# A change to a kernel

A Trainium2 kernel in raw Bass. Each change is traced through the code before it is run; then its result is given, and at the end why.

## The inputs

From the reference program:

~~~python
D_MODEL = 1024
BATCH = 1
SEQ = 512
DEPTH = 1
SG_WIDTH = 512
SG_GROUPS = 8
SG_GROUP_DIM = SG_WIDTH // SG_GROUPS
CHUNK = 128
CV_WIDTH = 512
CV_KERNEL = 31
SB_HEADS = 8
SB_HEAD_DIM = 64
SB_WIDTH = SB_HEADS * SB_HEAD_DIM
Q_BLOCK = 128
N_BRANCH = 3
D_FF = 2816
FFN_KERNEL = 3
IN_COLS = 2 * SG_WIDTH + 2 * CV_WIDTH + 3 * SB_WIDTH + N_BRANCH * D_MODEL
EPS = 1e-6
D_RNN = 1024
N_RNN_BLOCKS = 8
RNN_BLOCK = D_RNN // N_RNN_BLOCKS
CONV_WIDTH = 4
LRU_C = 8.0
HEAD_DIM = 64
N_Q_HEADS = 16
N_KV_HEADS = 4
Q_PER_KV = N_Q_HEADS // N_KV_HEADS
D_ATTN = N_Q_HEADS * HEAD_DIM
D_KV = N_KV_HEADS * HEAD_DIM
WINDOW = 128
BLOCK = 128
ROPE_DIM = HEAD_DIM // 4
ROPE_THETA = 500000.0
NORM_EPS = 1e-6
OFF_RNN_X = 0
OFF_RNN_G = OFF_RNN_X + D_RNN
OFF_Q = OFF_RNN_G + D_RNN
OFF_K = OFF_Q + D_ATTN
OFF_V = OFF_K + D_KV
OFF_ATTN_G = OFF_V + D_KV
OFF_MERGE_R = OFF_ATTN_G + D_ATTN
OFF_MERGE_A = OFF_MERGE_R + D_MODEL
D_IN = OFF_MERGE_A + D_MODEL
_drawn_inputs = setup_inputs
def setup_inputs(seed=0):
    out = dict(first_inputs(seed))
    for name, value in second_inputs(seed + 1).items():
        if name != "x":
            out[name + "_2"] = value
    return out
def setup_inputs(seed=0):
    import zlib
    import numpy as np
    out = dict(_drawn_inputs(seed))
    spreads = {}
    factors = {'sg_ln_g': 4.952,
     'sg_ln_b': 4.713,
     'cv_ln_g': 2.93,
     'cv_ln_b': 3.515,
     'q_norm_g': 7.554,
     'k_norm_g': 7.9,
     'norm_g_2': 8.0,
     'conv_b_2': 5.558,
     'lru_b_a_2': 42.343,
     'lru_b_x_2': 35.286,
     'attn_sinks_2': 38.72,
     'final_norm_g_2': 8.086}
    for name, (base, spread) in spreads.items():
        noise = np.random.default_rng([zlib.crc32(name.encode()), seed]).standard_normal(out[name].shape)
        drawn = base * np.exp(spread * noise) if base else spread * noise
        out[name] = __import__('jax').numpy.asarray(drawn.astype(out[name].dtype))
    for name, factor in factors.items():
        out[name] = (out[name] * factor).astype(out[name].dtype)
    return out
~~~

## The kernel

This version passes the check below. Parts that the changes do not touch are left out, as marked.

~~~python
import math
from contextlib import ExitStack
import concourse.bass as bass
from concourse import mybir
F32 = mybir.dt.float32
F32R = mybir.dt.float32r
ALU = mybir.AluOpType
ACT = mybir.ActivationFunctionType
AX = mybir.AxisListType
P = 128
SEQ = 512
TT = SEQ // P
D = 1024
KD = D // P
# ... lines 15 to 19 left out
DH = 64
D_FF = 2816
NF = D_FF // P
# ... lines 23 to 26 left out
KVH = 4
# ... lines 28 to 36 left out
U_C = U_B + 12
U_D = U_C + 36
U_E = U_D + 8
U_F = U_E + 2 * NF
U_G = U_F + NF
U_GA = U_G + 12
U_GR = U_GA + 8
U_H = U_GR + 16
# ... lines 45 to 52 left out
DR_F = DR_E + 2 * NF
DR_G = DR_F + KD
DR_GA = DR_G + 12
DR_GR = DR_GA + 8
DR_H = DR_GR + 16
# ... lines 58 to 80 left out
S_ATT = 140
# ... lines 82 to 94 left out
def program(nc, x, ln1_g, w_in, b_gate, sg_ln_g, sg_ln_b, sg_w, sg_b, w_a_out, cv_w, cv_b, cv_ln_g,
# ... lines 96 to 100 left out
    def at(name, shape, dt, kb):
        size = 4 * math.prod(shape[1:])
        assert base + int(kb * 1024) + size <= 229344, name
        return nc.alloc_sbuf_tensor_at(name, shape, dt, offset=base + int(kb * 1024))
    with ExitStack() as ctx:
# ... lines 106 to 108 left out
        XH = at("XH", [P, KD, SEQ], F32R, 48)
        XL = at("XL", [P, KD, SEQ], F32R, 64)
# ... lines 111 to 117 left out
        RBC = at("RBC", [P, SEQ], F32, 86)
        SGB = at("SGB", [P, KW, P], F32, 88)
        SMALL = at("SMALL", [P, 256], F32, 90)
# ... lines 121 to 126 left out
        QK = at("QK", [P, 2, TT, W], F32, 96)
        MERG = at("MERG", [P, KD, SEQ], F32, 96)
        XCM = at("XCM", [P, KD, SEQ], F32, 112)
        QKT = at("QKT", [P, 2, KW, SEQ], F32, 112)
        VATT = at("VATT", [P, TT, W], F32, 128)
        VSG = at("VSG", [P, TT, W], F32, 136)
        TG1 = at("TG1", [P, SEQ], F32, 144)
        CPAD = at("CPAD", [P, KW, 544], F32, 146)
        CACC = at("CACC", [P, KW, SEQ], F32, 155)
        UU = at("UU", [P, KW, SEQ], F32, 163)
        ATT = at("ATT", [P, KW, SEQ], F32, 171)
# ... lines 138 to 148 left out
        TMPY = at("TMPY", [P, SEQ], F32, 203)
        X1 = at("X1", [P, KD, SEQ], F32, 112)
# ... lines 151 to 157 left out
        YA = at("YA", [P, KD, SEQ], F32, 96)
        Q2 = at("Q2", [P, TT, D], F32, 128)
        YR = at("YR", [P, KD, SEQ], F32, 128)
        KDUP = at("KDUP", [P, TT, KVH, 2 * DH], F32, 144)
        LRUW = at("LRUW", [P, 2 * KD, P], F32, 144)
# ... lines 163 to 186 stand in the diff
        XSCR = nc.dram_tensor("x_channel_major", [P, KD * SEQ], F32, kind="Internal").ap()
        def sem(name):
            return ctx.enter_context(nc.semaphore(name))
        landed = [sem("landed0"), sem("landed1")]
# ... lines 191 to 196 stand in the diff
        ss_clear = sem("ss_clear")
        hi_done, lo_done = sem("hi_done"), sem("lo_done")
        unit_done = sem("unit_done")
        drained = sem("drained")
# ... lines 201 to 226 left out
        rope_ready, rt_t, q2t_ready = sem("rope_ready"), sem("rt_t"), sem("q2t_ready")
        ya_silu = sem("ya_silu")
        uc_first, uc_ready, bd_done = sem("uc_first"), sem("uc_ready"), sem("bd_done")
        gate_ri, tanh_ready, a_exp, a_sq = sem("gate_ri"), sem("tanh_ready"), sem("a_exp"), sem("a_sq")
# ... lines 231 to 240 stand in the diff
        quad_done, down_done, out_done = sem("quad_done"), sem("down_done"), sem("out_done")
        x2t_t, x2t_ready, fin_sq, fin_ms, fin_sd, fin_ready = (
# ... lines 243 to 257 left out
        def rows(w, r0, nr, c0, ncol):
            return w[0, r0 * P:(r0 + nr) * P, c0:c0 + ncol].rearrange("(k p) c -> p k c", p=P)
        def transfers():
# ... lines 261 to 277 left out
            for half in range(2):
                yield rows(w_down, NF - 4, 4, half * 512, 512)
            for c0 in (IN2_Q, IN2_Q + 512, IN2_KV):
                for r0 in (0, 4):
                    yield rows(w_in_2, r0, 4, c0, 512)
            for m in range(4):
                yield rows(w_in_2, 0, 8, IN2_GA + m * 256, 256)
            for m in range(4):
# ... lines 286 to 294 stand in the diff
        block = ctx.enter_context(nc.Block())
        @block.sync
        def _(sp):
            xt = x.rearrange("o (t p) d -> p (o t) d", p=P)
            for t in range(TT):
                sp.dma_start(XTOK[:, t, :], xt[:, t, :]).then_inc(x_in[t], 16)
            for p, src in enumerate(transfers()):
# ... lines 302 to 318 left out
                if p == U_C // 2 + 6:
                    sp.wait_ge(xscr_out, 16)
                    sp.wait_ge(sc_done, HEADS)
                    sp.dma_start(X1[:].rearrange("p k s -> p (k s)"), XSCR).then_inc(xres_in, 16)
                if p == U_GR // 2 + 1:
                    sp.wait_ge(q2t_ready, KD + KVH)
                    sp.dma_start(LRUW[:, 0:KD, :], lru_w_a_2[0].rearrange("n c d -> c n d"))\
# ... lines 326 to 331 stand in the diff
            for t in range(TT):
                sp.wait_ge(fin_ready, t + 1)
                sp.dma_start(out.rearrange("o (t p) d -> p (o t) d", p=P)[:, t, :], XT2[:, t, :])\
                  .then_inc(stored, 16)
            sp.wait_ge(stored, 16 * TT)
        @block.gpsimd
        def _(pool):
# ... lines 339 to 373 left out
            pool.memset(AM[:, 1:3, :], 0.0).then_inc(gchain, 1)
            n += 2
            pool.wait_ge(gchain, n)
            pool.affine_select(out=AM[:, 1, :], in_=AM[:, 1, :], compare_op=ALU.is_gt, fill=-BIG,
                               base=0, pattern=[[1, P]], channel_multiplier=-1).then_inc(consts, 1)
            pool.affine_select(out=AM[:, 2, :], in_=AM[:, 2, :], compare_op=ALU.is_ge, fill=-BIG,
# ... lines 380 to 402 stand in the diff
                n, r = src.shape[0], c
                assert r // P == (r + n - 1) // P
                act.dma_start(ROWS[r % P:r % P + n, r // P, :], src).then_inc(vec_in, 16)
# ... lines 406 to 429 left out
            def link(ins):
                nonlocal ns
                ins.then_inc(schain, 1)
                ns += 1
                act.wait_ge(schain, ns)
            def hi(n, i=0):
                act.wait_ge(landed[n // 2 % 2], 16 * (n // 4 + 1) + 16 * i)
                if n >= 4:
                    act.wait_ge(unit_done, n - 3 + 4 * i)
                act.activation(ring(WH, n), staged(n), ACT.Copy).then_inc(hi_done, 1)
# ... lines 440 to 512 left out
            for b in range(3):
                if b == 0:
                    act.wait_ge(tg_used, 8)
                    act.wait_ge(av_done, HEADS)
                    src = UU
                elif b == 1:
                    act.wait_ge(att_read, HEADS)
                    src = ATT
# ... lines 521 to 622 left out
            for m in range(KD):
                hi(U_GA + m + 4)
                act.wait_ge(rt_t, m + 1 + max(0, m - 4))
                act.activation(Q2T[:, m, :], PS[:, 4 + m % 2, :], ACT.Copy).then_inc(q2t_ready, 1)
                if m >= 4:
                    act.wait_ge(rt_t, 2 * m - 2)
                    act.activation(K2T[:, m - 4, P:], PS[:, 6 + m % 2, :], ACT.Copy)\
# ... lines 630 to 638 stand in the diff
                        act.activation(buf[:, par, idx, :], buf[:, par, idx, :], ACT.Exp,
                                       bias=SMALL[:, c0 + 4 + j:c0 + 5 + j],
                                       accum_out=SMALL[:, c0 + 12 + j:c0 + 13 + j])\
# ... lines 642 to 651 stand in the diff
            def first_tap(c):
                act.wait_ge(drained, DR_GR + 4 * (c // 2) + c % 2 + 1)
                if c >= 2:
                    act.wait_ge(iu_ready, c - 1)
                    act.wait_ge(bsq_ready, c - 1)
                act.activation(UC[c % 2][:], UP2[:, c % 2, 4:516], ACT.Identity,
                               scale=col(V_CW2 + 3 * KD + c), bias=col(V_CB2 + c))\
                   .then_inc(uc_first, 1)
# ... lines 660 to 667 left out
            def rec_exp(c):
                act.wait_ge(gate_ri, 2 * c + 2)
                act.activation(YR[:, c, :], RR[c % 2][:], ACT.Exp,
                               scale=SMALL[:, S_NSP8 + c:S_NSP8 + c + 1]).then_inc(a_exp, 1)
                act.activation(RR[c % 2][:], RR[c % 2][:], ACT.Tanh,
                               scale=SMALL[:, S_SP8 + c:S_SP8 + c + 1]).then_inc(tanh_ready, 1)
            def rec_root(c):
# ... lines 675 to 738 stand in the diff
                               .rearrange("p b c -> p (b c)"), ACT.Copy).then_inc(x2t_ready, 1)
            for i in range(4):
                hi(U_O + i + 4)
# ... lines 742 to 754 left out
        def _(dve):
            nv = 0
            def link(ins):
                nonlocal nv
                ins.then_inc(vchain, 1)
                nv += 1
                dve.wait_ge(vchain, nv)
            def lo(n, i=0):
                dve.wait_ge(hi_done, n + 1 + 4 * i)
                dve.tensor_tensor(ring(WL, n), staged(n), ring(WH, n).bitcast(F32), ALU.subtract)\
                   .then_inc(lo_done, 1)
# ... lines 766 to 798 left out
            for n in range(U_A, U_B + 4):
# ... lines 800 to 805 left out
                if n >= 4:
                    if t == 0:
                        dve.wait_ge(unit_done, U_A + 4 * j + 4)
                    dst = (QK[:, 0, t, :], QK[:, 1, t, :], VSG[:, t, :], VATT[:, t, :])[j]
# ... lines 810 to 857 left out
            def taps(k):
                nonlocal taps_done
                for _ in range(k):
# ... lines 861 to 869 left out
                    else:
                        dve.wait_ge(c_tap, taps_done - 1)
                        ins = dve.scalar_tensor_tensor(
# ... lines 873 to 886 left out
            for i in range(12):
                dve.wait_ge(unit_done, U_B + i + 1)
                if i in (0, 1, 4, 5):
                    c = i % 4 + (2 if i >= 4 else 0)
                    dst = CPAD[:, c, 32:]
# ... lines 892 to 949 left out
            for b in range(3):
                for q in range(2):
                    for r in range(6):
# ... lines 953 to 997 left out
                        if b == 1 and q == 1 and r == 3:
                            for c in range(KW):
                                dve.wait_ge(c_sq, c + 1)
                                if c:
                                    dve.wait_ge(c_ssum, c)
                                    ins = dve.tensor_tensor(TG0[:], TG0[:], TG1[:], ALU.add)
# ... lines 1004 to 1132 left out
            for v, nh in ((Q2[:].rearrange("p t (h d) -> p t h d", d=DH), 16),
# ... lines 1134 to 1144 left out
                link(dve.tensor_tensor(r_[3], a, sin, ALU.mult))
                dve.tensor_tensor(a, r_[0], r_[1], ALU.subtract).then_inc(rope_ready, 1)
                dve.tensor_tensor(b2, r_[2], r_[3], ALU.add).then_inc(rope_ready, 1)
            dve.wait_ge(rope_ready, 4)
            dve.tensor_copy(KDUP[:, :, :, DH:], KDUP[:, :, :, 0:DH]).then_inc(rope_ready, 1)
            for m in range(KD):
# ... lines 1151 to 1191 stand in the diff
                    ins = dve.scalar_tensor_tensor(
                        UC[c % 2][:], UP2[:, c % 2, 1 + j:1 + j + SEQ], col(V_CW2 + KD * j + c),
                        UC[c % 2][:], ALU.mult, ALU.add)
                    if j:
                        link(ins)
                    else:
                        ins.then_inc(uc_ready, 1)
            def rec_square(c):
                dve.wait_ge(a_sq, c + 1)
                dve.wait_ge(tanh_ready, c + 1)
                dve.scalar_tensor_tensor(RR[c % 2][:], UC[c % 2][:], 1.0, RR[c % 2][:], ALU.add,
                                         ALU.mult).then_inc(bsq_ready, 1)
            def rec_scan(c):
                dve.wait_ge(bsqrt, c + 1)
                dve.wait_ge(iu_ready, c + 1)
# ... lines 1207 to 1295 stand in the diff
            for t in range(TT):
                dve.wait_ge(x2t_ready, t + 1)
                v = XT2[:, t, 0:512]
                dve.tensor_tensor(v, PS[:, t, :], v, ALU.add).then_inc(drained, 1)
# ... lines 1300 to 1313 left out
        def _(pe):
            def mm(out_, lhsT, rhs, start, stop):
                return pe.matmul(out_, lhsT, rhs, start=start, stop=stop, skip_group_check=True)
# ... lines 1317 to 1323 left out
            def cm_unit(n, bank, mh, ml, i=0, ready=None):
                unit(n, i)
                wh, wl = ring(WH, n), ring(WL, n)
                for k in range(KD):
                    if ready:
                        ready(k)
                    last = split_mm(PS[:, bank, :], wh[:, k, :], wl[:, k, :], mh[:, k, :], ml[:, k, :],
                                    k == 0, k == KD - 1)
                last.then_inc(unit_done, 1)
# ... lines 1333 to 1356 left out
            def x_parts(e):
                def ready(k):
                    pe.wait_ge(xh_ready, KD * e + k + 1)
                    pe.wait_ge(xl_ready, KD * e + k + 1)
# ... lines 1361 to 1368 left out
            def tr(out_, in_):
                return pe.transpose(out_, in_, IDENT[:])
# ... lines 1371 to 1397 left out
            for i in range(12):
# ... lines 1399 to 1417 left out
                if 0 <= h < HEADS:
                    pe.wait_ge(a_ready, h + 1)
                    rows_ = slice(DH * (h % 2), DH * (h % 2) + DH)
# ... lines 1421 to 1435 left out
                if 0 <= h < HEADS:
# ... lines 1437 to 1443 left out
                    rows_ = slice(DH * (h % 2), DH * (h % 2) + DH)
# ... lines 1445 to 1460 left out
            def branch(b, i, ln):
                n0 = U_C + 12 * b
# ... lines 1463 to 1506 left out
            for m in range(KD):
                pe.wait_ge(drained, DR_D - 7 + m if m < 4 else DR_D + m - 3)
                def ready(k):
                    pe.wait_ge(mh_ready, k + 1)
                    pe.wait_ge(ml_ready, k + 1)
# ... lines 1512 to 1544 left out
            for half in range(2):
                n0 = U_G - 4 + 2 * half
# ... lines 1547 to 1589 left out
            def block_diagonal(c):
                pe.wait_ge(uc_ready, c + 1)
                if c:
                    pe.wait_ge(gate_ri, 2 * c)
                else:
# ... lines 1595 to 1678 stand in the diff
                pe.wait_ge(m2l_ready, k + 1)
            x_tokens(0)
            x_tokens(1)
            for u in range(4):
                tm_unit(U_O + u, u, 0, M2H, M2L, m2_parts, lambda t: pe.wait_ge(drained, DR_O))
# ... lines 1684 to 1707 left out
    return np.concatenate([np.cos(ang), np.sin(ang)], axis=1).astype(np.float32)
def kernel(**inputs):
# ... lines 1710 to 1716 stand in the diff
            for name, a in arrays.items()]
    out = nc.dram_tensor("out", inputs["x"].shape, F32, kind="ExternalOutput").ap()
# ... lines 1719 to 1721 left out
~~~

## The check

Each version is built for the chip and then run in the instruction-level simulator with its race detector on. The run must end, and the outputs must be finite and agree with the reference within bounds. A version can fail by a data race, a semaphore race, a deadlock, NaN or inf, wrong values, a read of memory that it has not written, or a refusal by the build. The simulator fills memory that was never written with NaN and refuses most reads of bytes that still belong to an earlier tile.

## Change 1, to the kernel above

~~~diff
--- before.py
+++ after.py
@@ -163,24 +163,27 @@
         V2 = at("V2", [P, TT, 256], F32, 152)
         Q2T = at("Q2T", [P, KD, SEQ], F32, 156)
         K2T = at("K2T", [P, KVH, P + SEQ], F32, 172)
-        AM = at("AM", [P, 3, P], F32, 182)
-        S2 = [at("S2A", [P, 2, 2, 256], F32, 183.5), None]
-        PT = at("PT", [P, 2, 2, 2, P], F32, 187.5)
-        UP2 = at("UP2", [P, 2, 516], F32, 191.5)
-        RT = at("RT", [P, 4, SEQ], F32, 196)
-        S2[1] = at("S2B", [P, 2, 2, 256], F32, 195.625)
-        RR = [at(f"RR{i}", [P, SEQ], F32, 199.625 + 2 * i) for i in range(2)]
-        II = [at(f"II{i}", [P, SEQ], F32, 203.625 + 2 * i) for i in range(2)]
+        AM = at("AM", [P, 3, P], F32, 82.5)
+        S2 = [at("S2A", [P, 2, 2, 256], F32, 182), at("S2B", [P, 2, 2, 256], F32, 190)]
+        PT = at("PT", [P, 2, 2, 2, P], F32, 186)
+        UP2 = at("UP2", [P, 2, 516], F32, 194)
+        RT = at("RT", [P, 4, SEQ], F32, 199)
+        RR = [at(f"RR{i}", [P, SEQ], F32, 198.0625 + 2 * i) for i in range(2)]
+        II = [at(f"II{i}", [P, SEQ], F32, 202.0625 + 2 * i) for i in range(2)]
+        GT = at("GT", [P, 4, SEQ], F32, 206.0625)
+        GS2 = at("GS2", [P, 4, SEQ], F32, 214.0625)
         UC = [at("UC0", [P, SEQ], F32, 80.5), at("UC1", [P, SEQ], F32, 88)]
-        GT = at("GT", [P, 2, SEQ], F32, 91)
-        BH2 = at("BH2", [P, KD, SEQ], F32R, 156)
-        BL2 = at("BL2", [P, KD, SEQ], F32R, 172)
-        MERG2 = at("MERG2", [P, KD, SEQ], F32, 128)
-        GS2 = at("GS2", [P, 2, SEQ], F32, 144)
+        SIG = at("SIG", [P, 2, SEQ], F32, 91)
+        BHR = at("BHR", [P, KD, SEQ], F32R, 112)
+        BLR = at("BLR", [P, KD, SEQ], F32R, 128)
+        BHA = at("BHA", [P, KD, SEQ], F32R, 156)
+        BLA = at("BLA", [P, KD, SEQ], F32R, 96)
+        MERG2 = at("MERG2", [P, KD, SEQ], F32, 198.0625)
+        TMP2 = at("TMP2", [P, SEQ], F32, 144)
         FG = at("FG", [P, D], F32, 148)
-        TMP2 = at("TMP2", [P, SEQ], F32, 152)
-        M2H = at("M2H", [P, KD, SEQ], F32R, 96)
-        M2L = at("M2L", [P, KD, SEQ], F32R, 188)
+        M2H = at("M2H", [P, KD, SEQ], F32R, 112)
+        M2L = at("M2L", [P, KD, SEQ], F32R, 128)
+        XRES = at("XRES", [P, KD, SEQ], F32, 172)
         XT2 = at("XT2", [P, TT, D], F32, 48)
         SQF = at("SQF", [P, D], F32, 64)
         PS = ctx.enter_context(nc.psum_tensor("PS", [P, 8, 512], F32))
@@ -191,6 +194,7 @@
         x_in = [sem(f"x_in{t}") for t in range(TT)]
         vec_in, bc_in, sgw_in = sem("vec_in"), sem("bc_in"), sem("sgw_in")
         xscr_out, xres_in = sem("xscr_out"), sem("xres_in")
+        x1_out, x1_in = sem("x1_out"), sem("x1_in")
         lruw_in, fg_in, stored = sem("lruw_in"), sem("fg_in"), sem("stored")
         consts = sem("consts")
         ss_added = sem("ss_added")
@@ -231,10 +235,12 @@
         bsq_ready, bsqrt, iu_ready, h_ready = (sem("bsq_ready"), sem("bsqrt"), sem("iu_ready"),
                                                sem("h_ready"))
         yr_ready, yg_sig, yg_ready = sem("yr_ready"), sem("yg_sig"), sem("yg_ready")
+        s2_rcp = sem("s2_rcp")
         s2_mask, qk2_done, s2_max, s2_exp, s2_ready, pt_t, pt_ready, pv_done, pv_read = (
             sem("s2_mask"), sem("qk2_done"), sem("s2_max"), sem("s2_exp"), sem("s2_ready"),
             sem("pt_t"), sem("pt_ready"), sem("pv_done"), sem("pv_read"))
         c_tap, y_tap = sem("c_tap"), sem("y_tap")
+        bha_ready, bla_ready = sem("bha_ready"), sem("bla_ready")
         bh2_ready, bl2_ready, gs2_ready, merged2 = (sem("bh2_ready"), sem("bl2_ready"),
                                                     sem("gs2_ready"), sem("merged2"))
         m2h_ready, m2l_ready = sem("m2h_ready"), sem("m2l_ready")
@@ -286,9 +292,11 @@
                 yield rows(w_in_2, 0, 8, IN2_U + m * 256, 256)
                 yield rows(w_in_2, 0, 8, IN2_G + m * 256, 256)
             for c0, w in ((IN2_MR, w_rnn_out_2), (IN2_MA, w_attn_out_2)):
-                for m in range(4):
-                    yield rows(w_in_2, 0, 8, c0 + m * 256, 256)
-                    yield rows(w, 0, 8, m * 256, 256)
+                for quad in range(2):
+                    for h in range(2):
+                        yield rows(w_in_2, 0, 8, c0 + quad * 512 + h * 256, 256)
+                    for h in range(2):
+                        yield rows(w, 0, 8, quad * 512 + h * 256, 256)
             for c in range(2):
                 for r0 in (0, 4):
                     yield rows(w_o_2, r0, 4, c * 512, 512)
@@ -326,6 +334,13 @@
                       .then_inc(lruw_in, 16)
                     sp.dma_start(LRUW[:, KD:, :], lru_w_x_2[0].rearrange("n c d -> c n d"))\
                       .then_inc(lruw_in, 16)
+                if p == U_G // 2 + 4:
+                    sp.wait_ge(drained, DR_G)
+                    sp.dma_start(XSCR, X1[:].rearrange("p k s -> p (k s)")).then_inc(x1_out, 16)
+                if p == U_H // 2 + 12:
+                    sp.wait_ge(x1_out, 16)
+                    sp.wait_ge(pv_read, 16)
+                    sp.dma_start(XRES[:].rearrange("p k s -> p (k s)"), XSCR).then_inc(x1_in, 16)
                 if p == U_H // 2 + 2:
                     sp.wait_ge(bd_done, KD)
                     sp.dma_start(FG[:], final_norm_g_2.partition_broadcast(P)).then_inc(fg_in, 16)
@@ -380,23 +395,35 @@
                                base=0, pattern=[[-1, P]], channel_multiplier=1).then_inc(consts, 1)
             pool.memset(K2T[:, :, 0:P], 0.0).then_inc(consts, 1)
             pool.memset(UP2[:, :, 0:4], 0.0).then_inc(consts, 1)
-            for m in range(KD // 2):
-                pool.wait_ge(yg_sig, 2 * m + 2)
-                pool.tensor_tensor(GT[:], GT[:], UP2[:, :, 4:516], ALU.mult).then_inc(yg_ready, 1)
-                for c in (2 * m, 2 * m + 1):
-                    pool.wait_ge(gate_ri, 2 * c + 2)
-                    pool.tensor_tensor(II[c % 2][:], II[c % 2][:], UC[c % 2][:], ALU.mult)\
-                        .then_inc(iu_ready, 1)
-                for c in (2 * m, 2 * m + 1):
-                    pool.wait_ge(a_exp, c + 1)
-                    pool.wait_ge(iu_ready, c + 1)
-                    pool.tensor_tensor(UC[c % 2][:], YR[:, c, :], YR[:, c, :], ALU.mult)\
-                        .then_inc(a_sq, 1)
-                pool.wait_ge(yg_ready, m + 1)
-                for c in (2 * m, 2 * m + 1):
-                    pool.wait_ge(h_ready, c + 1)
-                    pool.tensor_tensor(YR[:, c, :], YR[:, c, :], GT[:, c % 2, :], ALU.mult)\
-                        .then_inc(yr_ready, 1)
+            def window_scale(w):
+                v = S2[w % 2][:].rearrange("p a b c -> p (a b) c")
+                r = SMALL[:, S_ATT + 20 * (w % 2) + 16:S_ATT + 20 * (w % 2) + 20]
+                pool.wait_ge(s2_rcp, w + 1)
+                pool.tensor_tensor(v, v, r.unsqueeze(2).broadcast_to([P, 4, 256]), ALU.mult)\
+                    .then_inc(s2_ready, 1)
+            for j in range(33):
+                m, q = divmod(j, 4)
+                if q == 0 and 0 < m <= KD // 2:
+                    for c in (2 * m - 2, 2 * m - 1):
+                        pool.wait_ge(gate_ri, 2 * c + 2)
+                        pool.tensor_tensor(II[c % 2][:], II[c % 2][:], UC[c % 2][:], ALU.mult)\
+                            .then_inc(iu_ready, 1)
+                    for c in (2 * m - 2, 2 * m - 1):
+                        pool.wait_ge(a_exp, c + 1)
+                        pool.wait_ge(iu_ready, c + 1)
+                        pool.tensor_tensor(UC[c % 2][:], YR[:, c, :], YR[:, c, :], ALU.mult)\
+                            .then_inc(a_sq, 1)
+                    pool.wait_ge(yg_sig, 2 * m)
+                    g = GT[:, 2 * ((m - 1) % 2):2 * ((m - 1) % 2) + 2, :]
+                    pool.tensor_tensor(g, g, SIG[:], ALU.mult).then_inc(yg_ready, 1)
+                if j % 2 and j < 32:
+                    window_scale(j // 2)
+                if q == 3 and 0 < m <= KD // 2:
+                    for c in (2 * m - 2, 2 * m - 1):
+                        pool.wait_ge(yg_ready, m)
+                        pool.wait_ge(h_ready, c + 1)
+                        pool.tensor_tensor(YR[:, c, :], YR[:, c, :], GT[:, c % 4, :], ALU.mult)\
+                            .then_inc(yr_ready, 1)
         @block.scalar
         def _(act):
             def vec_rows(c, src):
@@ -630,9 +657,9 @@
                        .then_inc(q2t_ready, 1)
                 act.wait_ge(drained, DR_GA + m + 1)
                 act.activation(YA[:, m, :], YA[:, m, :], ACT.Silu).then_inc(ya_silu, 1)
-            def window_exp(s):
-                buf, c0 = S2[s % 2], S_ATT + 20 * (s % 2)
-                act.wait_ge(s2_max, s + 1)
+            def window_exp(w):
+                buf, c0 = S2[w % 2], S_ATT + 20 * (w % 2)
+                act.wait_ge(s2_max, w + 1)
                 for par in range(2):
                     for idx in range(2):
                         j = 2 * par + idx
@@ -642,10 +669,10 @@
                            .then_inc(s2_exp, 1)
                 act.activation(SMALL[:, c0 + 8:c0 + 12], SMALL[:, c0 + 8:c0 + 12],
                                ACT.Exp).then_inc(s2_exp, 1)
-            def window_pt(s):
-                act.wait_ge(pt_t, s + 1)
-                if s > 0:
-                    act.wait_ge(pv_done, s)
+            def window_pt(w):
+                act.wait_ge(pt_t, w + 1)
+                if w > 0:
+                    act.wait_ge(pv_done, w)
                 act.activation(PT[:].rearrange("p a b c d -> p (a b c d)"),
                                PS[:, 4:6, :].rearrange("p b c -> p (b c)"), ACT.Copy)\
                    .then_inc(pt_ready, 1)
@@ -675,64 +702,67 @@
                 act.wait_ge(bsq_ready, c + 1)
                 act.activation(RR[c % 2][:], RR[c % 2][:], ACT.Sqrt).then_inc(bsqrt, 1)
             def rnn_hi(ks):
+                act.wait_ge(x1_out, 16)
                 for k in ks:
                     act.wait_ge(yr_ready, k + 1)
-                    act.activation(BH2[:, k, :], YR[:, k, :], ACT.Copy).then_inc(bh2_ready, 1)
+                    act.activation(BHR[:, k, :], YR[:, k, :], ACT.Copy).then_inc(bh2_ready, 1)
+            def att_hi(ks):
+                act.wait_ge(qk2_done, 16)
+                for k in ks:
+                    act.wait_ge(pv_read, 4 * (k // 2) + 4)
+                    act.activation(BHA[:, k, :], YA[:, k, :], ACT.Copy).then_inc(bha_ready, 1)
+            def merge_gates(h):
+                for g in (h - 1, h):
+                    act.wait_ge(drained, DR_H + g + 1)
+                    act.activation(GS2[:, g % 4, :], GS2[:, g % 4, :], ACT.Sigmoid)\
+                       .then_inc(gs2_ready, 1)
+            def merge_high(m):
+                act.wait_ge(merged2, m + 1)
+                act.activation(M2H[:, m, :], MERG2[:, m, :], ACT.Copy).then_inc(m2h_ready, 1)
             act.wait_ge(consts, 13)
-            for s in range(16 + 3):
-                m, q = divmod(s, 4)
-                if s < 16:
-                    hi(U_GR + s + 4)
-                if 2 <= s < 18:
-                    window_pt(s - 2)
-                if q == 0 and m:
+            for j in range(48):
+                m, q = divmod(j, 4)
+                h = j - 16
+                hi(U_GR + j + 4)
+                if j % 2 and 3 <= j < 35:
+                    window_pt((j - 3) // 2)
+                if q == 0 and 0 < m <= KD // 2:
                     rec_sigmoid(2 * m - 1)
-                if q == 2 and s < 16:
+                if q == 1 and j < 16:
+                    first_tap(2 * m)
+                if q == 2 and j < 16:
                     first_tap(2 * m + 1)
-                if s < 16:
-                    window_exp(s)
-                if q == 0 and m:
+                if j % 2 == 0 and j < 32:
+                    window_exp(j // 2)
+                if q == 0 and 0 < m <= KD // 2:
                     rec_exp(2 * m - 2)
                     rec_exp(2 * m - 1)
-                if q == 1 and s < 16:
-                    first_tap(2 * m)
-                if q == 1 and m:
+                if q == 1 and 0 < m <= KD // 2:
                     rec_root(2 * m - 2)
                     rec_root(2 * m - 1)
-                if s == 17:
-                    act.wait_ge(qk2_done, 16)
-                    rnn_hi(range(5))
-                if q == 3 and s < 16:
+                if q == 3 and j < 16:
                     rec_sigmoid(2 * m)
                     for c in (2 * m, 2 * m + 1):
                         act.wait_ge(drained, DR_GR + 4 * m + 2 + c % 2 + 1)
-                        if c % 2 == 0:
-                            act.wait_ge(uc_ready, 2 * m + 2)
-                        act.activation(UP2[:, c % 2, 4:516], GT[:, c % 2, :], ACT.Sigmoid)\
+                        if m:
+                            act.wait_ge(yg_ready, m)
+                        act.activation(SIG[:, c % 2, :], GT[:, c % 4, :], ACT.Sigmoid)\
                            .then_inc(yg_sig, 1)
-            def merge_body(i0, i=0):
-                for r in range(4):
-                    hi(U_H + 4 * i0 + r + 4, i)
-                    if r < 2:
-                        act.wait_ge(drained, DR_H + 4 * i0 + r + 1 + 4 * i)
-                        act.activation(GS2[:, r, :], GS2[:, r, :], ACT.Sigmoid).then_inc(gs2_ready, 1)
-                if i0 >= 4:
-                    for m in (2 * i0 - 8, 2 * i0 - 7):
-                        act.wait_ge(merged2, m + 1 + 2 * i)
-                        act.activation(M2H[:, bass.ds(m + 2 * i, 1), :], MERG2[:, bass.ds(m + 2 * i, 1), :],
-                                       ACT.Copy).then_inc(m2h_ready, 1)
-            rnn_hi(range(5, KD))
-            merge_body(0)
-            with act.Fori(0, 3) as i:
-                merge_body(1, i)
-            act.wait_ge(unit_done, U_H + 16)
-            act.wait_ge(pv_read, 16)
-            for k in range(KD):
-                act.activation(BH2[:, k, :], YA[:, k, :], ACT.Copy).then_inc(bh2_ready, 1)
-            merge_body(4)
-            with act.Fori(0, 2) as i:
-                merge_body(5, i)
-            merge_body(7)
+                if h >= 0 and h % 8 in (1, 3):
+                    merge_gates(h)
+                if j == 18:
+                    rnn_hi(range(6))
+                if j == 19:
+                    rnn_hi((6, 7))
+                if j == 33:
+                    att_hi(range(6))
+                if j == 35:
+                    att_hi((6, 7))
+                if h >= 20 and h % 8 >= 4 and (h % 8 > 4):
+                    merge_high(4 * (h // 8 - 2) + h % 8 - 5)
+                if h in (24,):
+                    merge_high(3)
+            merge_high(7)
             for t in range(TT):
                 act.wait_ge(x2t_t, t + 1)
                 act.activation(XT2[:, t, :], PS[:, 4 + 2 * (t % 2):6 + 2 * (t % 2), :]
@@ -1151,41 +1181,38 @@
                 dve.wait_ge(unit_done, U_GA + m + 1)
                 dve.tensor_tensor(YA[:, m, :], PS[:, m % 2, :], RBC[:], ALU.mult).then_inc(drained, 1)
                 lo(U_GA + m + 4)
-            def window_read(s):
-                g, nb = divmod(s, TT)
-                dve.wait_ge(pv_done, s + 1)
+            def window_read(w):
+                g, nb = divmod(w, TT)
+                dve.wait_ge(pv_done, w + 1)
                 ya = YA[:, 2 * g:2 * g + 2, nb * P:(nb + 1) * P]
-                dve.tensor_tensor(ya, PS[:, 2, 0:256].rearrange("p (i q) -> p i q", q=P), ya, ALU.mult)\
+                dve.tensor_tensor(ya, PS[:, 4, 0:256].rearrange("p (i q) -> p i q", q=P), ya, ALU.mult)\
                    .then_inc(pv_read, 1)
-            def att(s, c, n=4):
-                return SMALL[:, S_ATT + 20 * (s % 2) + c:S_ATT + 20 * (s % 2) + c + n]
-            def window_max(s):
-                g, nb = divmod(s, TT)
-                buf = S2[s % 2]
-                dve.wait_ge(qk2_done, s + 1)
-                if s >= 2:
-                    dve.wait_ge(pt_t, s - 1)
+            def att(w, c, n=4):
+                return SMALL[:, S_ATT + 20 * (w % 2) + c:S_ATT + 20 * (w % 2) + c + n]
+            def window_max(w):
+                g, nb = divmod(w, TT)
+                buf = S2[w % 2]
+                dve.wait_ge(qk2_done, w + 1)
+                if w >= 2:
+                    dve.wait_ge(pt_t, w - 1)
                 mask = AM[:, 1:3, :] if nb else AM[:, 0:3:2, :]
                 for par in range(2):
                     dve.tensor_tensor(buf[:, par].rearrange("p i (b c) -> p i b c", b=2),
                                       PS[:, 6 + par, :].rearrange("p (i b c) -> p i b c", i=2, b=2),
                                       mask.unsqueeze(1).broadcast_to([P, 2, 2, P]),
                                       ALU.add).then_inc(s2_mask, 1)
-                dve.wait_ge(s2_mask, 2 * s + 2)
-                link(dve.tensor_reduce(att(s, 0).rearrange("p (a b) -> p a b", a=2), buf[:], AX.X, ALU.max))
+                dve.wait_ge(s2_mask, 2 * w + 2)
+                link(dve.tensor_reduce(att(w, 0).rearrange("p (a b) -> p a b", a=2), buf[:], AX.X, ALU.max))
                 sink = SINK[:, 4 * g:4 * g + 4].rearrange("p (i a) -> p a i", a=2)
-                m2 = att(s, 0).rearrange("p (a b) -> p a b", a=2)
+                m2 = att(w, 0).rearrange("p (a b) -> p a b", a=2)
                 link(dve.tensor_tensor(m2, m2, sink, ALU.max))
-                dve.tensor_scalar(att(s, 4), att(s, 0), -1.0, None, ALU.mult)
-                dve.tensor_tensor(att(s, 8).rearrange("p (a b) -> p a b", a=2), sink, m2, ALU.subtract)\
+                dve.tensor_scalar(att(w, 4), att(w, 0), -1.0, None, ALU.mult)
+                dve.tensor_tensor(att(w, 8).rearrange("p (a b) -> p a b", a=2), sink, m2, ALU.subtract)\
                    .then_inc(s2_max, 1)
-            def window_norm(s):
-                dve.wait_ge(s2_exp, 5 * s + 5)
-                link(dve.tensor_tensor(att(s, 16), att(s, 12), att(s, 8), ALU.add))
-                link(dve.reciprocal(att(s, 16), att(s, 16)))
-                v = S2[s % 2][:].rearrange("p a b c -> p (a b) c")
-                dve.tensor_tensor(v, v, att(s, 16).unsqueeze(2).broadcast_to([P, 4, 256]), ALU.mult)\
-                   .then_inc(s2_ready, 1)
+            def window_rcp(w):
+                dve.wait_ge(s2_exp, 5 * w + 5)
+                link(dve.tensor_tensor(att(w, 16), att(w, 12), att(w, 8), ALU.add))
+                dve.reciprocal(att(w, 16), att(w, 16)).then_inc(s2_rcp, 1)
             def rec_conv(c):
                 dve.wait_ge(uc_first, c + 1)
                 for j in (2, 1, 0):
@@ -1207,89 +1234,87 @@
                 link(dve.tensor_tensor(RR[c % 2][:], RR[c % 2][:], II[c % 2][:], ALU.mult))
                 dve.tensor_tensor_scan(YR[:, c, :], YR[:, c, :], RR[c % 2][:], 0.0, ALU.mult, ALU.add)\
                    .then_inc(h_ready, 1)
+            def rnn_low(ks):
+                for k in ks:
+                    dve.wait_ge(bh2_ready, k + 1)
+                    dve.tensor_tensor(BLR[:, k, :], YR[:, k, :], BHR[:, k, :].bitcast(F32),
+                                      ALU.subtract).then_inc(bl2_ready, 1)
+            def att_low(ks):
+                for k in ks:
+                    dve.wait_ge(bha_ready, k + 1)
+                    dve.tensor_tensor(BLA[:, k, :], YA[:, k, :], BHA[:, k, :].bitcast(F32),
+                                      ALU.subtract).then_inc(bla_ready, 1)
+            def merge_low(m):
+                dve.wait_ge(m2h_ready, m + 1)
+                dve.tensor_tensor(M2L[:, m, :], MERG2[:, m, :], M2H[:, m, :].bitcast(F32),
+                                  ALU.subtract).then_inc(m2l_ready, 1)
+            def drain(j):
+                m, q = divmod(j, 4)
+                h = j - 16
+                dve.wait_ge(unit_done, U_GR + j + 1)
+                if j < 16:
+                    if q < 2:
+                        dst = UP2[:, q, 4:516]
+                    else:
+                        dst = GT[:, 2 * (m % 2) + q - 2, :]
+                        if m >= 2:
+                            dve.wait_ge(yr_ready, 2 * m + q - 5)
+                    dve.tensor_tensor(dst, PS[:, j % 2, :], RBC[:], ALU.mult).then_inc(drained, 1)
+                elif h % 8 < 4:
+                    if h >= 8:
+                        dve.wait_ge(drained, DR_H + h - 3)
+                    dve.tensor_tensor(GS2[:, h % 4, :], PS[:, j % 2, :], RBC[:], ALU.mult)\
+                       .then_inc(drained, 1)
+                else:
+                    mm = 4 * (h // 8 % 2) + h % 4
+                    dve.wait_ge(gs2_ready, 4 * (h // 8) + h % 4 + 1)
+                    if h < 16:
+                        dve.tensor_tensor(MERG2[:, mm, :], PS[:, j % 2, :], GS2[:, h % 4, :], ALU.mult)\
+                           .then_inc(drained, 1)
+                    else:
+                        if mm:
+                            dve.wait_ge(merged2, mm)
+                        dve.tensor_tensor(TMP2[:], PS[:, j % 2, :], GS2[:, h % 4, :], ALU.mult)\
+                           .then_inc(drained, 1)
+                        dve.wait_ge(drained, DR_H + h + 1)
+                        dve.tensor_tensor(MERG2[:, mm, :], MERG2[:, mm, :], TMP2[:], ALU.add)\
+                           .then_inc(merged2, 1)
             dve.wait_ge(consts, 13)
             dve.wait_ge(ya_silu, KD)
-            for s in range(19):
-                m, q = divmod(s, 4)
-                if s < 16:
-                    dve.wait_ge(unit_done, U_GR + s + 1)
-                    if q < 2:
-                        dst = UP2[:, q, 4:516]
-                        if m:
-                            dve.wait_ge(yg_ready, m)
-                    else:
-                        dst = GT[:, q - 2, :]
-                        if m:
-                            dve.wait_ge(yr_ready, 2 * m + q - 3)
-                    dve.tensor_tensor(dst, PS[:, s % 2, :], RBC[:], ALU.mult).then_inc(drained, 1)
-                if s >= 3:
-                    window_read(s - 3)
-                if s < 16:
-                    lo(U_GR + s + 4)
-                if q == 1 and m:
+            for j in range(48):
+                m, q = divmod(j, 4)
+                h = j - 16
+                drain(j)
+                lo(U_GR + j + 4)
+                if h >= 20 and h % 8 > 4:
+                    merge_low(4 * (h // 8 - 2) + h % 8 - 5)
+                if h == 24:
+                    merge_low(3)
+                if j % 2 == 0 and 4 <= j < 36:
+                    window_read(j // 2 - 2)
+                if j % 2 == 0 and j < 32:
+                    window_max(j // 2)
+                if j % 2 and j < 32:
+                    window_rcp(j // 2)
+                if q == 1 and j < 16:
+                    rec_conv(2 * m)
+                if q == 2 and j < 16:
+                    rec_conv(2 * m + 1)
+                if q == 1 and 0 < m <= KD // 2:
                     rec_square(2 * m - 2)
                     rec_square(2 * m - 1)
-                if s < 16:
-                    window_max(s)
-                if 1 <= s <= 16:
-                    window_norm(s - 1)
-                if q == 2 and s < 16:
-                    rec_conv(2 * m + 1)
-                if q == 1 and s < 16:
-                    rec_conv(2 * m)
-                if q in (1, 2) and m:
-                    rec_scan(2 * m + q - 3)
-                if s == 18:
-                    dve.wait_ge(qk2_done, 16)
-                    for k in range(5):
-                        dve.wait_ge(bh2_ready, k + 1)
-                        dve.tensor_tensor(BL2[:, k, :], YR[:, k, :], BH2[:, k, :].bitcast(F32),
-                                          ALU.subtract).then_inc(bl2_ready, 1)
-            def low_parts(src, ks, n0):
-                for k in ks:
-                    dve.wait_ge(bh2_ready, n0 + k + 1)
-                    dve.tensor_tensor(BL2[:, k, :], src[:, k, :], BH2[:, k, :].bitcast(F32),
-                                      ALU.subtract).then_inc(bl2_ready, 1)
-            def merge_body(i0, i=0):
-                for r in range(4):
-                    n = U_H + 4 * i0 + r
-                    dve.wait_ge(unit_done, n + 1 + 4 * i)
-                    if r < 2:
-                        if i0:
-                            dve.wait_ge(drained, DR_H + 4 * i0 + r - 1 + 4 * i)
-                        dve.tensor_tensor(GS2[:, r, :], PS[:, r, :], RBC[:], ALU.mult)\
-                           .then_inc(drained, 1)
-                    else:
-                        m = 2 * (i0 % 4) + r - 2
-                        tile = MERG2[:, bass.ds(m + 2 * i, 1), :]
-                        if i0 >= 4 and m:
-                            dve.wait_ge(merged2, m + 2 * i)
-                        dve.wait_ge(gs2_ready, 2 * i0 + r - 1 + 2 * i)
-                        dst = tile if i0 < 4 else TMP2[:].unsqueeze(1)
-                        dve.tensor_tensor(dst, PS[:, r:r + 1, :], GS2[:, r - 2:r - 1, :], ALU.mult)\
-                           .then_inc(drained, 1)
-                        if i0 >= 4:
-                            dve.wait_ge(drained, DR_H + 4 * i0 + r + 1 + 4 * i)
-                            dve.tensor_tensor(tile, tile, TMP2[:].unsqueeze(1), ALU.add)\
-                               .then_inc(merged2, 1)
-                    lo(n + 4, i)
-                if i0 >= 4:
-                    for m in (2 * i0 - 8, 2 * i0 - 7):
-                        dve.wait_ge(m2h_ready, m + 1 + 2 * i)
-                        dve.tensor_tensor(M2L[:, bass.ds(m + 2 * i, 1), :],
-                                          MERG2[:, bass.ds(m + 2 * i, 1), :],
-                                          M2H[:, bass.ds(m + 2 * i, 1), :].bitcast(F32),
-                                          ALU.subtract).then_inc(m2l_ready, 1)
-            low_parts(YR, range(5, KD), 0)
-            merge_body(0)
-            with dve.Fori(0, 3) as i:
-                merge_body(1, i)
-            dve.wait_ge(pv_read, 16)
-            low_parts(YA, range(KD), KD)
-            merge_body(4)
-            with dve.Fori(0, 2) as i:
-                merge_body(5, i)
-            merge_body(7)
+                if (q == 3 and 0 < m < KD // 2) or j == 18:
+                    rec_scan(2 * m - 2)
+                    rec_scan(2 * m - 1)
+                if j == 18:
+                    rnn_low(range(6))
+                if j == 19:
+                    rnn_low((6, 7))
+                if j == 34:
+                    att_low(range(6))
+                if j == 35:
+                    att_low((6, 7))
+            merge_low(7)
             for i in range(4):
                 lo(U_O + i + 4)
             dve.wait_ge(unit_done, U_O + 4)
@@ -1595,84 +1620,78 @@
                     pe.wait_ge(lruw_in, 32)
                 mm(PS[:, 2, :], LRUW[:, c, :], UC[c % 2][:], True, True)
                 mm(PS[:, 3, :], LRUW[:, KD + c, :], UC[c % 2][:], True, True).then_inc(bd_done, 1)
-            for s in range(19):
-                if s < 16:
-                    pe.wait_ge(drained, DR_GR + s - 1)
-                    cm_unit(U_GR + s, s % 2, XH, XL)
-                elif s < 18:
-                    pe.wait_ge(drained, DR_GR + s - 1)
-                    cm_unit(U_H + s - 16, s % 2, XH, XL)
-                if s >= 3:
-                    g, nb = divmod(s - 3, TT)
-                    pe.wait_ge(pt_ready, s - 2)
-                    if s >= 4:
-                        pe.wait_ge(pv_read, s - 3)
-                        pe.wait_ge(gate_ri, 2 * (s // 4) + 2 * ((s - 1) // 4))
-                    kbs = (0, 1) if nb else (1,)
+            def window_scores(w):
+                g, nb = divmod(w, TT)
+                if w == 0:
+                    pe.wait_ge(q2t_ready, KD + KVH)
+                    pe.wait_ge(consts, 13)
+                else:
+                    pe.wait_ge(s2_mask, 2 * w)
+                for par in range(2):
+                    rows_ = slice(par * DH, (par + 1) * DH)
+                    for idx in range(2):
+                        last = mm(PS[:, 6 + par, idx * 256:idx * 256 + 256],
+                                  Q2T[rows_, 2 * g + idx, nb * P:(nb + 1) * P],
+                                  K2T[rows_, g, nb * P:nb * P + 256], True, True)
+                last.then_inc(qk2_done, 1)
+            def window_turn(w):
+                pe.wait_ge(s2_ready, w + 1)
+                if w:
+                    pe.wait_ge(pt_ready, w)
+                    pe.wait_ge(pv_read, w)
+                else:
+                    pe.wait_ge(q2t_ready, KD + KVH)
+                for kb in range(2):
                     for par in range(2):
-                        for kb in kbs:
-                            last = mm(PS[par * DH:(par + 1) * DH, 2, 0:256],
-                                      V2[:, nb - 1 + kb, g * DH:(g + 1) * DH],
-                                      PT[:, kb, par].rearrange("p i q -> p (i q)"),
-                                      kb == kbs[0], kb == 1)
-                    last.then_inc(pv_done, 1)
-                if 2 <= s < 18:
-                    pe.wait_ge(s2_ready, s - 1)
-                    if s >= 3:
-                        pe.wait_ge(pt_ready, s - 2)
-                    else:
-                        pe.wait_ge(q2t_ready, KD + KVH)
-                    for kb in range(2):
-                        for par in range(2):
-                            for idx in range(2):
-                                c = (2 * par + idx) * P
-                                last = tr(PS[:, 4 + kb, c:c + P],
-                                          S2[s % 2][:, par, idx, kb * P:(kb + 1) * P])
-                    last.then_inc(pt_t, 1)
-                if s < 16:
-                    g, nb = divmod(s, TT)
-                    if s == 0:
-                        pe.wait_ge(q2t_ready, KD + KVH)
-                        pe.wait_ge(consts, 13)
-                    if s >= 1:
-                        pe.wait_ge(s2_mask, 2 * s)
-                    for par in range(2):
-                        rows_ = slice(par * DH, (par + 1) * DH)
                         for idx in range(2):
-                            last = mm(PS[:, 6 + par, idx * 256:idx * 256 + 256],
-                                      Q2T[rows_, 2 * g + idx, nb * P:(nb + 1) * P],
-                                      K2T[rows_, g, nb * P:nb * P + 256], True, True)
-                    last.then_inc(qk2_done, 1)
-                if s % 4 == 3 or s and s % 4 == 0:
-                    pe.wait_ge(pv_read, s - 2)
-                    block_diagonal(s // 2 - 1)
-            def merge_body(i0, i):
-                for r in range(2 if i0 == 0 else 0, 4):
-                    if i0 == 0:
-                        pe.wait_ge(gate_ri, 2 * KD)
-                    else:
-                        pe.wait_ge(drained, DR_H + 4 * i0 - 4 + r + 1 + 4 * i)
-                    n = U_H + 4 * i0 + r
-                    if r < 2:
-                        cm_unit(n, r, XH, XL, 4 * i)
-                    else:
-                        def ready(k):
-                            pe.wait_ge(bh2_ready, 2 * i0 + k + 1)
-                            pe.wait_ge(bl2_ready, 2 * i0 + k + 1)
-                        cm_unit(n, r, BH2, BL2, 4 * i, ready if i0 in (0, 4) and r == 2 else None)
-            merge_body(0, 0)
-            with pe.Fori(0, 3) as i:
-                merge_body(1, i)
-            merge_body(4, 0)
-            with pe.Fori(0, 3) as i:
-                merge_body(5, i)
+                            c = (2 * par + idx) * P
+                            last = tr(PS[:, 4 + kb, c:c + P], S2[w % 2][:, par, idx, kb * P:(kb + 1) * P])
+                last.then_inc(pt_t, 1)
+            def window_values(w):
+                g, nb = divmod(w, TT)
+                pe.wait_ge(pt_ready, w + 1)
+                kbs = (0, 1) if nb else (1,)
+                for par in range(2):
+                    for kb in kbs:
+                        last = mm(PS[par * DH:(par + 1) * DH, 4, 0:256],
+                                  V2[:, nb - 1 + kb, g * DH:(g + 1) * DH],
+                                  PT[:, kb, par].rearrange("p i q -> p (i q)"),
+                                  kb == kbs[0], kb == 1)
+                last.then_inc(pv_done, 1)
+            def rnn_parts(k):
+                pe.wait_ge(bh2_ready, k + 1)
+                pe.wait_ge(bl2_ready, k + 1)
+            def att_parts(k):
+                pe.wait_ge(bha_ready, k + 1)
+                pe.wait_ge(bla_ready, k + 1)
+            for j in range(48):
+                m, q = divmod(j, 4)
+                h = j - 16
+                pe.wait_ge(drained, DR_GR + j - 1)
+                if h < 0 or h % 8 < 4:
+                    cm_unit(U_GR + j, j % 2, XH, XL)
+                elif h < 16:
+                    cm_unit(U_GR + j, j % 2, BHR, BLR, 0, rnn_parts if h == 4 else None)
+                else:
+                    cm_unit(U_GR + j, j % 2, BHA, BLA, 0, att_parts if h == 20 else None)
+                if j % 2 and 3 <= j < 35:
+                    window_turn((j - 3) // 2)
+                if j % 2 == 0 and 4 <= j < 36:
+                    window_values(j // 2 - 2)
+                if j % 2 == 0 and j < 32:
+                    window_scores(j // 2)
+                if q == 3 and j < 16:
+                    block_diagonal(2 * m)
+                if q == 0 and 0 < m <= KD // 2:
+                    block_diagonal(2 * m - 1)
             pe.wait_ge(pv_read, 16)
+            pe.wait_ge(x1_in, 16)
             def x_tokens(t):
                 if t >= 2:
                     pe.wait_ge(x2t_ready, t - 1)
                 for k in range(KD):
                     last = tr(PS[:, 4 + 2 * (t % 2) + k // 4, k % 4 * P:(k % 4 + 1) * P],
-                              X1[:, k, t * P:(t + 1) * P])
+                              XRES[:, k, t * P:(t + 1) * P])
                 last.then_inc(x2t_t, 1)
             def m2_parts(k):
                 pe.wait_ge(m2h_ready, k + 1)
@@ -1710,7 +1729,7 @@
     import numpy as np
     import concourse.bacc as bacc
     from concourse.bass_utils import run_bass_kernel_spmd
-    nc = bacc.Bacc("TRN2", target_bir_lowering=False, num_devices=1)
+    nc = bacc.Bacc("TRN2", target_bir_lowering=False, num_devices=1, dynamic_dma_scratch_size=1024)
     arrays = {f"in_{name}": np.ascontiguousarray(inputs[name]) for name in INPUTS}
     arrays["in_rope"] = rope_table()
     args = [nc.dram_tensor(name, a.shape, mybir.dt.from_np(a.dtype), kind="ExternalInput").ap()
~~~

### Trace

1. Hunks in order.
 - Allocations: AM, S2, PT, UP2, RT, RR, II move. GT and GS2 grow to four slots. SIG, BHR/BLR, BHA/BLA and XRES are new. MERG2, TMP2, M2H, M2L move.
 - Semaphores `x1_out`, `x1_in`, `s2_rcp`, `bha_ready`, `bla_ready` appear.
 - Merge weights are fetched in quads of four units.
 - SP stores X1 to XSCR and reloads it as XRES.
 - Pool gets `window_scale` and a 33-trip loop.
 - ACT, DVE and PE get 48-trip loops, with one attention window every two trips. PV moves from bank 2 to bank 4. The Fori loops around `merge_body` go.
 - The DMA scratch is set to 1024 bytes.

2. Space. The highest tile is GS2: 214.0625 KiB + 4·512·4 B = 222.0625 KiB = 227392 B. The limit is 229344 B, which leaves 1952 B for `base`. The line forming `base` is left out. The old top, II1, ended at 205.625 + 2 = 207.625 KiB = 212608 B, so the old `base` was at most 16736 B. The new argument shrinks the scratch to 1024 B, which is consistent with a fit. The printed lines give no refusal.

3. Neighbouring tiles. K2T ends at 182, S2A is 182–186, PT 186–190, S2B 190–194. UP2 takes 4128 B, ending at 198.03125, and RR starts at 198.0625. RR and II end at 206.0625, where GT starts; GT ends at 214.0625. UC0 ends at 82.5, where AM begins, and AM ends at 84. Who else uses 82.5–84 or 194–198 earlier stands partly in omitted lines, so nothing is concluded there.

4. In-place low parts. BLR is at 128 like YR, and BLA at 96 like YA. `BLR[k] = YR[k] - BHR[k]` writes exactly the bytes it reads, after `bh2_ready`, which follows ACT's read of the same YR[k]. The att pair has the same shape behind `bha_ready`. BHR lies over X1, and ACT first waits `x1_out` at 16. These hold.

5. Weight order. h = 0–3 are gate columns and 4–7 output columns, and likewise in each later group of eight. `mm = 4 * (h // 8 % 2) + h % 4` matches: h = 4 gives 0, h = 15 gives 7, h = 20 gives 0 again. Drains total 16 + 32, in line with `DR_H = DR_GR + 16`.

6. XRES at 172–188 covers K2T, S2A and part of PT. SP waits `pv_read` at 16, which comes after every score, transpose and PV product. PE waits `x1_in` before the transposes. Ordered.

7. First trips by hand.
 - j = 0: PE does unit 0 and `window_scores(0)`, DVE drains and runs max(0), ACT runs exp(0).
 - j = 1: ACT `first_tap(0)` needs drained DR_GR+1, met by drain 0. DVE rcp(0) needs `s2_exp` 5, met by exp(0). `rec_conv(0)` needs `uc_first` 1, met. Pool scale(0) follows.
 - j = 2: scores(1), `first_tap(1)`, exp(1), max(1), `rec_conv(1)` all proceed. `uc_first` is 2.
 - j = 3: PE turn(0) and `block_diagonal(0)`, ACT pt(0), sigmoid(0) and the two SIG sigmoids, DVE rcp(1). All are met.

8. Trip j = 4 (m = 1, q = 0). PE values(0) needs `pt_ready` 1, met at ACT j = 3. `block_diagonal(1)` needs `uc_ready` 2 and `gate_ri` 2. ACT: sigmoid(1), exp(2), `rec_exp(0)`, `rec_exp(1)`. DVE: drain 4, read(0), max(2). Pool: iu for c = 0, 1, then `a_sq` for c = 0, 1, then the GT·SIG product. So `iu_ready` = 2, `a_sq` = 2 and `tanh_ready` = 2 are reachable. Bank 4 is handed on in order: values(0) follows pt(0), and turn(1) waits `pv_read` 1.

9. Trip j = 5 (m = 1, q = 1) is the first with c = 2. Is the UC0 handover still satisfiable? ACT issues hi(U_GR+9), pt(1), then `first_tap(2)`, which holds `act.wait_ge(iu_ready, c - 1)` and `act.wait_ge(bsq_ready, c - 1)`. It therefore needs `bsq_ready` ≥ 1. Only `rec_square` increments `bsq_ready`, and none has run yet.

10. Where is `rec_square(0)`? The DVE body has, in this order, `if q == 1 and j < 16: rec_conv(2 * m)`, then the q == 2 conv, then `if q == 1 and 0 < m <= KD // 2: rec_square(2 * m - 2)`. At j = 5 DVE therefore reaches `rec_conv(2)` before `rec_square(0)`. `rec_conv(2)` begins with `dve.wait_ge(uc_first, c + 1)`, that is `uc_first` ≥ 3.

11. Could anything else raise either semaphore? `uc_first` rises by 1 only in `first_tap`. The calls before the blocked one are first_tap(0) and first_tap(1), so it stands at 2. `bsq_ready` stands at 0, since j = 1 has m = 0 and no square. ACT waits for DVE's square, and DVE waits for ACT's tap. Each wait sits in its own engine's instruction stream ahead of the increment the other needs; the Trainium skill's architecture page gives each engine its own program counter, synchronised only through semaphores. Nothing later in either stream can run past its wait.

12. Was this closed before? The removed DVE loop had `if q == 1 and m: rec_square(...)` ahead of `window_max`, with `rec_conv(2 * m)` near the end. Square(0) thus ran at s = 5 before conv(2), and the same tap wait was met. The diff swaps the two. `first_tap`, `rec_conv` and `rec_square` keep their waits; their bodies are untouched.

13. Do the other engines break the cycle? Pool at j = 5 runs scale(2), which needs rcp(2); that precedes `rec_conv(2)` on DVE and is met. Pool's next need is for later rcps. PE goes on to unit 6 (`drained` DR_GR+5 is there) but needs `lo_done` and then drains that DVE never issues. SP blocks on ring space. All stop.

14. Remaining places, briefly. MERG2 over RR and II is written first at h = 4, after `rnn_low` has passed `bh2_ready` 8 and so the scans. TMP2 and FG over LRUW come after the block-diagonal products. No earlier certain fault shows in the printed lines; the omitted early users of the moved bytes stay a lesser risk.

15. Weighing: the circular wait at j = 5 does not depend on timing and is met on every schedule. The expected result is a hang between ACT's `first_tap(2)` and DVE's `rec_conv(2)`.

Verdict before the run: it deadlocks (chance of passing: 3 in 100).

### Result

The version deadlocked.

~~~text
DeadlockException: Deadlock detected!
simulate(): machine quiescent with 29 timeline(s) still parked — deadlock:
  core 0 I-1652: parked on SemWait { wait: SyncWait { sync_type: semaphore, id: 191, ant_name: Some("bsq_ready"), wait_mode: sem_ge_imm, wait_value: Some(1), wait_reg: None }, receive_overhead_ns: 8 }
  core 0 I-337: parked on SemWait { wait: SyncWait { sync_type: semaphore, id: 120, ant_name: Some("lo_done"), wait_mode: sem_ge_imm, wait_value: Some(170), wait_reg: None }, receive_overhead_ns: 0 }
  core 0 I-3604: parked on SemWait { wait: SyncWait { sync_type: semaphore, id: 184, ant_name: Some("uc_first"), wait_mode: sem_ge_imm, wait_value: Some(3), wait_reg: None }, receive_overhead_ns: 7 }
  core 0 I-524: parked on SemWait { wait: SyncWait { sync_type: semaphore, id: 198, ant_name: Some("s2_rcp"), wait_mode: sem_ge_imm, wait_value: Some(4), wait_reg: None }, receive_overhead_ns: 35 }
[cut]
~~~

## Trying a fix

Steps 9 to 12 found this: `bsq_ready` ≥ 1 is `first_tap(2)` and `uc_first` ≥ 3 is `rec_conv(2)`, while `s2_rcp` ≥ 4 is Pool's `window_scale(3)`, starved behind them. The list is cut. DVE must issue its squares before `rec_conv(2 * m)`; the waits protect UC and stay.

~~~diff
--- before.py
+++ after.py
@@ -1297,11 +1297,11 @@
                 if j % 2 and j < 32:
                     window_rcp(j // 2)
+                if q == 1 and 0 < m <= KD // 2:
+                    rec_square(2 * m - 2)
+                    rec_square(2 * m - 1)
                 if q == 1 and j < 16:
                     rec_conv(2 * m)
                 if q == 2 and j < 16:
                     rec_conv(2 * m + 1)
-                if q == 1 and 0 < m <= KD // 2:
-                    rec_square(2 * m - 2)
-                    rec_square(2 * m - 1)
                 if (q == 3 and 0 < m < KD // 2) or j == 18:
                     rec_scan(2 * m - 2)
~~~

At j = 5 the squares need `a_sq` and `tanh_ready` at 2, both raised by Pool and ACT at j = 4, so `first_tap(2)` and then `rec_conv(2)` proceed; j = 9 and 13 repeat this. No count or space total changes. The later handovers traced to j = 47 close. What remains is a fault that the hang hid, likeliest an early user, in left-out lines, of bytes that moved, such as AM at 82.5, or the left-out waits of `rec_sigmoid`. Chance of passing: 77 in 100.

The patched version passed the check.

The pass confirms that moving the squares ahead of `rec_conv(2 * m)` cures the cycle. No wait is added or dropped, and nothing of the change is given up: only DVE's order at q == 1 moves. The run also clears, in the simulator, the handovers and moved bytes that the forecast left open on left-out lines. The patched version was not run on a chip.

## Why change 1 failed

A wait in one engine's stream can be met only if the increment it needs is not queued behind a wait that depends on it in turn. That follows from the in-order streams of ACT and DVE.

The same waits stood in the passing kernel, protected there by `rec_square` preceding `rec_conv(2 * m)` at s = 5.

A chip would likely hang too (not run): the Trainium skill's architecture page gives each engine its own instruction stream, synchronised only through semaphores.

The trace in hindsight. The trace's verdict was right. Steps 9 to 11 decided it, and the message confirms both waits and both values.

Step 13 is false where it says PE "needs `lo_done` and then drains that DVE never issues". By j = 5 DVE has issued `lo(U_GR + 9)` and six drains, enough for units 6 and 7 by every printed count. PE's first printed wait that cannot be met is `pv_read` 2 in `window_turn(2)`, since `window_read(1)` belongs to j = 6. The parked `lo_done` wait of 170 is likely SP's.

The patched version's pass settles, in the simulator, the space fit of step 2 and the early users of moved bytes left open in steps 3 and 14. Those steps rested on left-out lines.

To carry over. When a change reorders calls whose waits and increments cross between in-order engine streams, list each call's waits and increments. Then trace the new order on every engine involved, at least through the first trip on which each conditional or buffer-reuse wait applies; here the deciding one is j = 5, where c = 2 reuses UC0.
